# A change to a kernel

A Trainium2 kernel in raw Bass. Each change is traced through the code before it is run; then its result is given, and at the end why.

## The inputs

From the reference program:

~~~python
D_MODEL = 1024
BATCH = 1
SEQ = 256
DEPTH = 1
DEC_BATCH = 8
DEC_SEQ = 16
PAST_LEN = 128
CHUNK = 64
D_MIX = D_MODEL
D_RET = D_MIX // 2
D_CONV = D_MIX - D_RET
N_RET_HEADS = 4
HEAD_DIM = D_RET // N_RET_HEADS
CONV_W = 3
N_EXPERTS = 32
TOP_K = 4
D_FF = D_MODEL
SWIGLU_LIMIT = 7.0
SWIGLU_ALPHA = 1.702
ROPE_BASE = 10000.0
LN_EPS = 1e-5
GN_EPS = 1e-5
MOE_BLOCK = 128
DEEPNORM_ALPHA = (2.0 * DEPTH) ** 0.25
DEEPNORM_BETA = (8.0 * DEPTH) ** -0.25
D_IN_PROJ = 4 * D_RET + 3 * D_CONV
kernel_name = "hybrid_retention_shortconv_moe_step"
_drawn_inputs = setup_inputs
def setup_inputs(seed: int = 0) -> dict:
    key = jax.random.key(seed)
    ks = jax.random.split(key, 24)
    f32 = jnp.float32
    nrm = lambda k, shape, scale: jax.random.normal(k, shape, f32) * scale
    return {
        "x_prompt": nrm(ks[0], (BATCH, SEQ, D_MODEL), 1.0),
        "x_sample": nrm(ks[1], (DEC_BATCH, DEC_SEQ, D_MODEL), 1.0),
        "state_retention": nrm(ks[2], (DEPTH, DEC_BATCH, N_RET_HEADS, HEAD_DIM, HEAD_DIM), 0.3),
        "state_conv": nrm(ks[3], (DEPTH, DEC_BATCH, CONV_W - 1, D_CONV), 1.0),
        "w_in": nrm(ks[4], (DEPTH, D_MODEL, D_IN_PROJ), D_MODEL ** -0.5),
        "beta_ret": 1.0 + nrm(ks[5], (DEPTH, D_RET), 0.02),
        "beta_conv": 1.0 + nrm(ks[6], (DEPTH, D_CONV), 0.02),
        "conv_w": nrm(ks[7], (DEPTH, CONV_W, D_CONV), CONV_W ** -0.5),
        "conv_b": nrm(ks[8], (DEPTH, D_CONV), 0.02),
        "w_out": nrm(ks[9], (DEPTH, D_MIX, D_MODEL), D_MIX ** -0.5 * DEEPNORM_BETA),
        "ln1_g": 1.0 + nrm(ks[10], (DEPTH, D_MODEL), 0.02),
        "ln1_b": nrm(ks[11], (DEPTH, D_MODEL), 0.02),
        "w_router": nrm(ks[12], (DEPTH, D_MODEL, N_EXPERTS), D_MODEL ** -0.5),
        "b_router": nrm(ks[13], (DEPTH, N_EXPERTS), 0.01),
        "w_gu": nrm(ks[14], (DEPTH, N_EXPERTS, D_MODEL, 2 * D_FF), D_MODEL ** -0.5),
        "b_gu": nrm(ks[15], (DEPTH, N_EXPERTS, 2 * D_FF), 0.01),
        "w_down": nrm(ks[16], (DEPTH, N_EXPERTS, D_FF, D_MODEL), D_FF ** -0.5 * DEEPNORM_BETA),
        "b_down": nrm(ks[17], (DEPTH, N_EXPERTS, D_MODEL), 0.01),
        "ln2_g": 1.0 + nrm(ks[18], (DEPTH, D_MODEL), 0.02),
        "ln2_b": nrm(ks[19], (DEPTH, D_MODEL), 0.02),
    }
def setup_inputs(seed=0):
    import zlib
    import numpy as np
    out = dict(_drawn_inputs(seed))
    spreads = {}
    factors = {'beta_ret': 4.618,
     'beta_conv': 3.648,
     'conv_b': 3.727,
     'b_router': 3.477,
     'b_gu': 8.0,
     'b_down': 8.0,
     'ln2_g': 2.895,
     'ln2_b': 2.841}
    for name, (base, spread) in spreads.items():
        noise = np.random.default_rng([zlib.crc32(name.encode()), seed]).standard_normal(out[name].shape)
        drawn = base * np.exp(spread * noise) if base else spread * noise
        out[name] = __import__('jax').numpy.asarray(drawn.astype(out[name].dtype))
    for name, factor in factors.items():
        out[name] = (out[name] * factor).astype(out[name].dtype)
    return out
~~~

## The kernel

This version passes the check below. Parts that the changes do not touch are left out, as marked.

~~~python
import math
from contextlib import ExitStack
import numpy as np
import concourse.bass as bass
from concourse import mybir
F32 = mybir.dt.float32
BF16 = mybir.dt.bfloat16
F32R = mybir.dt.float32r
I32 = mybir.dt.int32
U32 = mybir.dt.uint32
ALU = mybir.AluOpType
ACT = mybir.ActivationFunctionType
AXX = mybir.AxisListType.X
D = 1024
KC = D // 128
SEQ, STREAMS, STEP = 256, 8, 16
PAST = 128
T = SEQ + STREAMS * STEP
NT = T // 128
PT = SEQ // 128
DR = 512
H, HD = 4, 128
DC = 512
CT = DC // 128
# ... lines 25 to 37 left out
RING = 12
WIDE = 16
# ... lines 40 to 51 left out
LATE = tuple(range(WIDE, WIDE + 4))
# ... lines 53 to 91 left out
    same = (p[None, :] // STEP) == (p[:, None] // STEP)
# ... lines 93 to 99 left out
def build(nc, x_tok, x_t, s_ret, conv_in, w_in, w_out, chan, beta_ret, ln1, ln2, w_router, b_router,
          w_gu, b_gu, w_down, b_down, consts, mconsts, dmask, y_out, retp_out, rets_out, conv_out):
    carry = constants()[3]
    es = ExitStack()
    with es:
        def sb(name, shape, dt=F32, ctx=es):
            return ctx.enter_context(nc.sbuf_tensor(name, shape, dt))
        def sem(name):
            return es.enter_context(nc.semaphore(name))
# ... lines 109 to 132 left out
        minus_half = sb("minus_half", [128, H])
        ln1_t = sb("ln1_t", [128, 2, KC])
        ident = cst[:, C_ID:C_ID + 128]
        banks = es.enter_context(nc.psum_tensor("bank", [128, 8, 512], F32))
        bank = [banks[:, i, :] for i in range(8)]
# ... lines 138 to 146 left out
        vv = sb("vv", [128, NT, DR], ctx=mix)
        zu = sb("zu", [128, CT * (ZW + CW)], ctx=mix)
        st0 = sb("st0", [128, H, STREAMS * HD], ctx=mix)
        kk = sb("kk", [128, NT, DR], ctx=mix)
        tmp = sb("tmp", [128, 2, DR], ctx=mix)
# ... lines 152 to 157 left out
        cin = sb("cin", [128, CT, STREAMS, 2], ctx=mix)
        ust = sb("ust", [128, CT, 2 + 2 * STREAMS], ctx=mix)
        gst = sb("gst", [128, NT, H, 6], ctx=mix)
        gmv = sb("gmv", [128, NT, H, 2], ctx=mix)
        gve = sb("gve", [128, NT, H], ctx=mix)
        grs = sb("grs", [128, NT, H], ctx=mix)
# ... lines 164 to 187 left out
        scores = hflat[:, 0:H * 512].rearrange("p (h n) -> p h n", h=H)
        qmask = hflat[:, H * 512:H * 512 + 1024]
# ... lines 190 to 224 left out
        side_again = {j: sem(f"side_again{j}") for j in (LATE[0], LATE[2], LATE[3])}
        piece_used = sem("piece_used")
        first_in = [sem(f"first_in{k}") for k in range(4)]
        xt_in, x_in, cst_in, mcst_in, dm_in, st_in = map(sem, ("xt_in", "x_in", "cst_in", "mcst_in", "dm_in", "st_in"))
        chan_in, bias_in, ln1_in, ln2_in, router_in = map(sem, ("chan_in", "bias_in", "ln1_in", "ln2_in", "router_in"))
        y_stored, retp_stored, conv_stored = map(sem, ("y_stored", "retp_stored", "conv_stored"))
        rets_stored = [sem(f"rets_stored{h}") for h in range(H)]
# ... lines 232 to 234 left out
        bias_split = sem("bias_split")
        x_hi_ready, x_lo_ready, w_hi_ready, w_lo_ready, half_used = map(
            sem, ("x_hi_ready", "x_lo_ready", "w_hi_ready", "w_lo_ready", "half_used"))
        tok_mm, rotated, v_out, g_sig, g_out = map(sem, ("tok_mm", "rotated", "v_out", "g_sig", "g_out"))
        qk_t, qk_t_out = sem("qk_t"), sem("qk_t_out")
        score_mm, score_out = sem("score_mm"), sem("score_out")
        qm_ready, qm_used = sem("qm_ready"), sem("qm_used")
        chan_mm, c_out, u_out, conv_ready = map(sem, ("chan_mm", "c_out", "u_out", "conv_ready"))
        gn_var, gn_rstd, o_free, o_ready_m = map(sem, ("gn_var", "gn_rstd", "o_free", "o_ready_m"))
        kd_ready, stp_mm, stp_out = sem("kd_ready"), sem("stp_mm"), sem("stp_out")
        vm_ready, sts_mm, sts_out = sem("vm_ready"), sem("sts_mm"), sem("sts_out")
        ust_out, tap_ready = sem("ust_out"), sem("tap_ready")
# ... lines 247 to 269 left out
        comb_mm, y_added = sem("comb_mm"), sem("y_added")
        out_ready_v, y_shift, y_scaled, y_gained = map(sem, ("out_ready_v", "y_shift", "y_scaled", "y_gained"))
        y_pool, y_centred, y_done = map(sem, ("y_pool", "y_centred", "y_done"))
        last_banks = (6, 7, 0, 1, 2, 3)
        down_banks = (4, 5)
        comb_banks = (2, 3, 4, 2, 3, 4)
        def mixer_room(i):
            return PARTS + (i - MIX_PIECES) % (RING - PARTS)
        def room(n):
            return ring[:, n, :] if n < RING else old_rooms[:, n - RING, :]
        def out_words(n, c):
            return mixer_room(IN_PIECES + 2 * n + c // 4), slice((c % 4) * 512, (c % 4 + 1) * 512)
# ... lines 282 to 287 left out
        def rooms(n, units):
            r = ring[:, n:n + units, :] if n < RING else old_rooms[:, n - RING:n - RING + units, :]
            return r.rearrange("p a b -> p (a b)")
        mixer_fills = [sum(mixer_room(i) == n for i in range(1, MIX_PIECES)) if n < RING else 0 for n in range(WIDE)]
# ... lines 292 to 303 left out
        runs = [(j, GU_UNITS) for j in range(0, 2 * GU_PIECES, GU_UNITS)] \
# ... lines 305 to 314 left out
        def tok_done(eng, group, t):
            if t < NT - 1:
                eng.wait_ge(tok_mm, (NT - 1) * group + t + 1)
            else:
                eng.wait_ge(piece_used, 2 * (group + 1))
        def chan_done(eng, group, c):
            if c < CT - 1:
                eng.wait_ge(chan_mm, (CT - 1) * (group - 4) + c + 1)
            else:
                eng.wait_ge(piece_used, 2 * (group + 1))
        block = es.enter_context(nc.Block())
        @block.sync
        def _(sp):
# ... lines 328 to 339 left out
            def mixer_piece(i):
                if i >= RING - PARTS:
                    sp.wait_ge(piece_used, i - (RING - PARTS) + 1)
# ... lines 343 to 348 left out
            def load_mixer_tables():
                sp.dma_start(cst[:, :], consts).then_inc(cst_in, 16)
                sp.dma_start(chn[:, :, :], chan).then_inc(chan_in, 16)
                sp.dma_start(btr[:, :], beta_ret).then_inc(chan_in, 16)
                sp.dma_start(cin[:, :, :, :], conv_in).then_inc(chan_in, 16)
                sp.dma_start(dm, dmask).then_inc(dm_in, 16)
            def load_states(*heads):
                for h in heads:
                    sp.dma_start(st0[:, h, :].rearrange("p (b e) -> p b e", b=STREAMS),
                                 s_ret[:, h].rearrange("b d e -> d b e")).then_inc(st_in, 16)
# ... lines 359 to 399 left out
            def aside_pieces(pair, ea, eb):
# ... lines 401 to 405 left out
                for j, units in cycled[:ahead] + aside + cycled[ahead:]:
                    if j == LATE[0]:
                        sp.wait_ge(piece_used, used + LATE[0] + (1 if pair == 1 else 2))
# ... lines 409 to 411 left out
                    elif j == LATE[2]:
                        k = (LATE[2] - LATE[0]) * 256
                        rows = w_down[bass.ds(ea, 1), k:k + 128 * DN_RUN, :].rearrange("e (p k) n -> p e (k n)", p=128)
                        for n, dst in ((0, last_old), (1, in_lnp)):
                            sp.wait_ge(piece_used, used + LATE[n + (1 if pair == 1 else 2)] + 1)
                            sp.dma_start(dst.unsqueeze(1), rows[:, :, n * PW:(n + 1) * PW])\
                                .then_inc(side_again[LATE[n + 2]], 16)
# ... lines 419 to 433 left out
            free = RING - OUT_PIECES
            def first_room(g):
                expert_piece(piece_of[g], 0, 1, room(g % WIDE)).then_inc(slot_full[g % WIDE], 16)
            def first_side(j):
                expert_piece(j, 0, 1, side[j]).then_inc(side_full[j], 16)
            late_rooms = HIGH_ROOMS[0][1:] + HIGH_ROOMS[1]
            for n in range(PARTS, free):
# ... lines 441 to 465 stand in the diff
            sp.wait_ge(h_raw, 2 * NT)
            first_side(LATE[3])
            sp.wait_ge(logit_mm, NT)
            for j in EARLY:
                first_side(j)
            for g in range(WIDE, FIRST_FILLS):
                sp.wait_ge(piece_used, MIX_PIECES + piece_of[g - WIDE] + 1)
                first_room(g)
# ... lines 474 to 498 left out
            sp.wait_ge(conv_stored, 16)
        @block.tensor
        def _(pe):
            def products(i, h, tiles, operands, bank_free=None):
                parts = w_parts[:, (2 * i + h) % PARTS, :, :].rearrange("p s (k n) -> p s k n", n=512)
                for n, (x, w) in enumerate(((x_hi, 0), (x_lo, 0), (x_hi, 1))):
# ... lines 505 to 513 left out
                    for t in range(tiles):
                        if bank_free and n == h == i % 2 == 0:
                            bank_free(t)
                        for k in range(2):
                            c = 4 * (i % 2) + 2 * h + k
                            out, lhs, rhs = operands(t, x[:, c, :], parts[:, w, k, :])
# ... lines 520 to 528 stand in the diff
                            elif h and i % 2:
# ... lines 530 to 538 stand in the diff
            w = room(mixer_room(0)).rearrange("p (k n) -> p k n", n=512)
            for k in range(2):
                pe.wait_ge(first_in[k], 32)
# ... lines 542 to 557 left out
            for n, (src, b) in enumerate(((qo, 0), (qo, 1), (qo, 2), (kk, 7), (kk, 6), (kk, 0))):
                if n == 5:
                    pe.wait_ge(qk_t_out, 1)
                for h in range(H):
                    mm = pe.transpose(bank[b][:, h * 128:(h + 1) * 128],
                                      src[:, n % 3, h * 128:(h + 1) * 128], ident)
                mm.then_inc(qk_t, 1)
            def banks_after_v(c):
                if c < NT:
                    pe.wait_ge(v_out, c + 1)
                else:
                    pe.wait_ge(qk_t_out, 5)
            chan_proj(4, banks_after_v)
            pe.wait_ge(qk_t_out, 6)
            for h, b in enumerate((0, 1, 2, 7)):
                pe.matmul(bank[b][:, 0:256], kT[:, h, 0:128], qT[:, h, 0:256], start=True, stop=True)
# ... lines 574 to 622 stand in the diff
                pe.wait_ge(mixed_hi_ready, c + 1)
                pe.wait_ge(out_hi_ready, c + 1)
                pe.wait_ge(out_lo_ready[0], c + 1)
                for t in range(NT):
                    if c == 0:
                        pe.wait_ge(o_t_out, t + 1)
                    out, x = bank[mix_banks[t][0]][:, :], mixed_hi[:, c, t * 128:(t + 1) * 128]
                    pe.matmul(out, x, out_hi(0, c), start=(c == 0), stop=False)
                    pe.matmul(out, x, out_lo(0, c), start=False, stop=False)
            def out_low(c):
                pe.wait_ge(mixed_lo_ready, c + 1)
                for t in range(NT):
                    mm = pe.matmul(bank[mix_banks[t][0]][:, :], mixed_lo[:, c, t * 128:(t + 1) * 128], out_hi(0, c),
                                   start=False, stop=(c == KC - 1))
                    if c >= KC - 2 and t == NT - 1:
                        mm.then_inc(piece_used, 1)
                    elif c == KC - 1:
                        mm.then_inc(mix_low_mm, 1)
            def wout(t, chunks):
                for c in chunks:
                    x_h, x_l = mixed_hi[:, c, t * 128:(t + 1) * 128], mixed_lo[:, c, t * 128:(t + 1) * 128]
                    out = bank[mix_banks[t][1]][:, :]
                    if t == 0:
                        pe.wait_ge(out_hi_ready, KC + c + 1)
                    pe.matmul(out, x_h, out_hi(1, c), start=(c == 0), stop=False)
                    if t == 0:
                        pe.wait_ge(out_lo_ready[1], c + 1)
                    pe.matmul(out, x_h, out_lo(1, c), start=False, stop=False)
                    mm = pe.matmul(out, x_l, out_hi(1, c), start=False, stop=(c == KC - 1))
                if t == NT - 1:
                    mm.then_inc(piece_used, 1)
                elif c == KC - 1:
                    mm.then_inc(mix_mm, 1)
# ... lines 656 to 687 left out
            def gather_first(t, chunks):
                pe.wait_ge(norm_ready, 2 * t + 2)
                for c in chunks:
                    mm = pe.matmul(bank[6 + c // 4][:, (c % 4) * 128:(c % 4 + 1) * 128],
                                   hid[:, t, c * 128:(c + 1) * 128], onehot[:, t, :],
                                   start=(t == 0 and c % 4 == 0), stop=(t == NT - 1), skip_group_check=True)
                    if t == NT - 1 and c % 4 == 3:
                        mm.then_inc(half_gathered, 1)
            def gate_up_bias(a):
                for n in range(2):
# ... lines 698 to 721 stand in the diff
                wout(t, range(4, KC))
            def keep_busy(columns):
                pe.matmul(bank[1][:, 0:columns], ident, cst[:, 0:columns], start=True, stop=True)
# ... lines 725 to 786 left out
            def gates():
                for t in range(NT):
                    pe.matmul(bank[5][:, T:T + 2], onehot[:, t, :], gate_2[:, t, :], start=(t == 0), stop=(t == NT - 1),
                              skip_group_check=True)
# ... lines 791 to 943 left out
        def _(act):
# ... lines 945 to 947 left out
            def high_parts(*halves):
                for n in halves:
                    i, h = n // 2, n % 2
                    if i:
                        mixer_wait(act, i)
                        if h:
                            act.wait_ge(piece_used, i)
                            act.wait_ge(w_lo_ready, n - 2)
                        elif i > 1:
                            act.wait_ge(half_used, i - 1)
                            act.wait_ge(w_lo_ready, n - 2)
                    w = room(mixer_room(i))[:, h * (PW // 2):(h + 1) * (PW // 2)]
                    act.copy(w_parts[:, n % PARTS, 0, :], w).then_inc(w_hi_ready, 1)
            for k in range(KC):
# ... lines 962 to 965 left out
                act.copy(x_hi[:, k, :], x_landed[:, k, :]).then_inc(x_hi_ready, 1)
# ... lines 967 to 972 left out
            high_parts(14, 15, 16)
            for t in range(NT):
                tok_done(act, 3, t)
                act.copy(vv[:, t, :], bank[3 + t][:, :]).then_inc(v_out, 1)
            for n, (dst, b) in enumerate(((qT, 0), (qT, 1), (qT, 2), (kT, 7), (kT, 6), (kT, 0))):
                act.wait_ge(qk_t, n + 1)
                act.copy(dst[:, :, (n % 3) * 128:(n % 3 + 1) * 128],
                         bank[b][:, :].rearrange("p (h n) -> p h n", h=H)).then_inc(qk_t_out, 1)
                if n == 2:
                    high_parts(17)
            high_parts(18, 19, 20)
            act.wait_ge(bias_split, 1)
            for c in range(CT):
                chan_done(act, 4, c)
                act.copy(z[:, c, 0:T], bank[3 + c][:, 0:T]).then_inc(c_out, 1)
            def out_high_parts(n, chunks):
                for c in chunks:
                    if c % 4 == 0:
# ... lines 991 to 1014 stand in the diff
            act.dma_start(xy[:, :, :], x_tok.rearrange("(t p) n -> p t n", p=128)).then_inc(x_in, 16)
            act.wait_ge(chan_in, 48)
            for h, b in enumerate((0, 7, 2, 1)):
                act.wait_ge(o_t, h + 1)
                act.activation(qkt[:, h, :], bank[b][:, 0:T], ACT.Copy, scale=btr[:, h:h + 1])\
                    .then_inc(o_t_out, 1)
                act.wait_ge(o_t_out, h + 1)
                act.copy(mixed_hi[:, h, :], qkt[:, h, :]).then_inc(mixed_hi_ready, 1)
            for c in range(CT):
# ... lines 1024 to 1037 stand in the diff
            act_banks = ((0, 1), (7, 3), (2, 4))
            def copy_h_t(t, n):
                act.wait_ge(h_t, 2 * t + n + 1)
                act.copy(xt[:, 4 * n:4 * n + 4, t * 128:(t + 1) * 128],
                         bank[act_banks[t][n]][:, :].rearrange("p (k n) -> p k n", k=4)).then_inc(h_t_out, 1)
            for t in range(NT):
                copy_h_t(t, 0)
                copy_h_t(t, 1)
            for t in range(NT):
                act.wait_ge(row_shift, t + 1)
                for n in range(2):
                    o = slice(n * 512, (n + 1) * 512)
# ... lines 1050 to 1059 left out
            def copy_gates(n):
                act.wait_ge(gt_mm, n)
                act.copy(gt[:, :], bank[5][:, 0:T])
                for a in range(2):
                    r = slice(64 * a, 64 * a + 64)
                    act.copy(gate_s[r, :], bank[5][r, T + a:T + a + 1]).then_inc(gt_ready, 1)
# ... lines 1066 to 1072 left out
            def pair(p, first=False, last=False):
                copy_gates(p + 1)
                for a in range(2):
# ... lines 1076 to 1078 left out
                    act.copy(act_t[:, a, :, :].rearrange("p k n -> p (k n)"), bank[5][:, :]).then_inc(act_t_ready, 1)
                    if first and a == 0:
                        act.wait_ge(r_t, 1)
                        act.copy(tr[:, 0, :], bank[6][0:E, 0:T]).then_inc(r_t_out, 1)
                        act.copy(tr[:, 1, :], bank[7][0:E, 0:T]).then_inc(r_t_out, 1)
# ... lines 1084 to 1111 left out
        def _(pool):
            pool.memset(minus_half[:, :], -0.5).then_inc(pool_ready, 1)
            pool.wait_ge(pool_ready, 1)
            def low_parts(*halves):
                for n in halves:
                    i, h = n // 2, n % 2
                    pool.wait_ge(w_hi_ready, n)
                    w = room(mixer_room(i))[:, h * (PW // 2):(h + 1) * (PW // 2)]
                    pool.tensor_tensor(w_parts[:, n % PARTS, 1, :], w, w_parts[:, n % PARTS, 0, :].bitcast(F32),
                                       ALU.subtract).then_inc(w_lo_ready, 1)
            low_parts(*range(1, 8))
# ... lines 1123 to 1133 stand in the diff
            def row_rstd(t):
                pool.wait_ge(ln_var, t + 1)
                n = t % NT
                pool.tensor_tensor(rstd[:, n:n + 1], veps[:, n:n + 1], minus_half[:, 0:1], ALU.pow)\
                    .then_inc(ln_rstd, 1)
            pool.wait_ge(cst_in, 16)
            pool.wait_ge(v_out, NT)
# ... lines 1141 to 1146 stand in the diff
            for n in range(2):
                pool.tensor_tensor(wr_parts[:, :, n, :], wr[:, :, :], ln1_t[:, n, :].unsqueeze(2)
                                   .to_broadcast([128, KC, E]), ALU.mult).then_inc(wr_ready, 1)
# ... lines 1150 to 1153 left out
            for n in range(2):
                pool.wait_ge(y_scaled, n + 1)
                o = slice(n * 512, (n + 1) * 512)
                pool.tensor_tensor(xy[:, 0, o], xy[:, 0, o], lnp[:, 0, o], ALU.mult).then_inc(y_gained, 1)
                row_rstd(NT + 1 + n)
                pool.wait_ge(y_gained, n + 1)
                pool.tensor_tensor(xy[:, 0, o], xy[:, 0, o], lnp[:, 1, o], ALU.add).then_inc(y_pool, 1)
        @block.vector
        def _(dve):
# ... lines 1163 to 1167 left out
            dve.memset(tmp[:, 0, 0:256], 0.0).then_inc(zeros_ready, 1)
# ... lines 1169 to 1192 left out
            for t in range(NT):
                dve.wait_ge(g_sig, t + 1)
                dve.tensor_tensor(gg[:, t, :], gg[:, t, :], bank[t][:, :], ALU.mult).then_inc(g_out, 1)
            dve.wait_ge(bias_in, 96)
            link(dve.tensor_copy(biasp[:, :], bias32))
            for n in (1, 2):
                for m in range(n, 3):
                    r = slice(E * m, E * (m + 1))
                    ins = dve.tensor_tensor(bias32[r, :], bias32[r, :], biasp[r, :], ALU.subtract)
                    link(ins)
                    ins = dve.tensor_copy(biasp[r, :], bias32[r, :])
                    if n < m:
                        link(ins)
            ins.then_inc(bias_split, 1)
            dve.wait_ge(dm_in, 16)
            dve.wait_ge(pool_ready, 2)
            for h, b in enumerate((0, 1, 2, 7)):
                dve.wait_ge(score_mm, h + 1)
                dve.tensor_tensor(scores[:, h, :], bank[b][:, :], dm[:, h * 512:(h + 1) * 512], ALU.mult)\
                    .then_inc(score_out, 1)
            def q_slabs(h):
                flat = qmask[:, h * 256:(h + 1) * 256]
                for_b = bass.AP(tensor=flat.tensor, offset=flat.offset,
                                ap=[list(flat.ap[0]), [64, STREAMS // 2], [32 + STEP, 2], [1, STEP]])
                dve.tensor_tensor(for_b, qT[:, h, SEQ:].rearrange("p (j r i) -> p j r i", r=2, i=STEP),
                                  mcst[:, M_QD + h * STEP:M_QD + (h + 1) * STEP].unsqueeze(1).unsqueeze(1)
                                  .to_broadcast([128, STREAMS // 2, 2, STEP]), ALU.mult).then_inc(qm_ready, 1)
            for h in range(H):
                q_slabs(h)
            def out_low_parts(n, chunks):
                for c in chunks:
                    dve.wait_ge(out_hi_ready, KC * n + c + 1)
# ... lines 1225 to 1247 stand in the diff
                                        kk[:, t, :].rearrange("p (h d) -> p h d", h=H),
# ... lines 1249 to 1254 stand in the diff
                    ins = dve.bn_stats(gst[:, t, h, :], bank[t][:, h * 128:(h + 1) * 128])
                link(ins)
                for h in range(H):
                    ins = dve.bn_aggr(gmv[:, t, h, :], gst[:, t, h, :])
                link(ins)
                dve.tensor_scalar_add(gve[:, t, :], gmv[:, t, :, 1], EPS).then_inc(gn_var, 1)
            for t in range(NT):
                dve.wait_ge(gn_rstd, t + 1)
                for h in range(H):
# ... lines 1264 to 1271 stand in the diff
                    link(ins)
                for c in range(CT):
                    ins = dve.scalar_tensor_tensor(z[:, c, :], u[:, c, tap:tap + ZW], chn[:, c, tap:tap + 1],
                                             z[:, c, :], ALU.mult, ALU.add)
            link(ins)
            for c in range(CT):
                chan_done(dve, 6, c)
                b = bank[3 + c]
                dve.scalar_tensor_tensor(qkt[:, H + c, 0:SEQ], b[:, 0:SEQ], chn[:, c, 4:5], z[:, c, 0:SEQ],
                                         ALU.mult, ALU.mult)
                zs = z[:, c, SEQ + 2:SEQ + 2 + (STREAMS - 1) * (STEP + 2) + STEP]
                zs = bass.AP(tensor=zs.tensor, offset=zs.offset,
                             ap=[list(zs.ap[0]), [STEP + 2, STREAMS], [1, STEP]])
# ... lines 1285 to 1296 stand in the diff
            mix_banks = ((0, 1), (7, 3), (2, 4))
            def mixed_low(*chunks):
                for c in chunks:
                    dve.wait_ge(mixed_hi_ready, c + 1)
                    dve.tensor_tensor(mixed_lo[:, c, :], qkt[:, c, :], mixed_hi[:, c, :].bitcast(F32), ALU.subtract)\
                        .then_inc(mixed_lo_ready, 1)
            def residual(t, n):
                b, o = bank[mix_banks[t][n]], slice(n * 512, (n + 1) * 512)
# ... lines 1305 to 1308 left out
                dve.scalar_tensor_tensor(hid[:, t, o], xy[:, t, o], ALPHA, b[:, :], ALU.mult, ALU.add)\
# ... lines 1310 to 1314 left out
            def logit_offset(t):
# ... lines 1316 to 1319 left out
                dve.scalar_tensor_tensor(lg[:, t, :], wr_sum[:, 0, :], shift[:, t:t + 1], wr_sum[:, 1, :],
                                         ALU.mult, ALU.add).then_inc(row_off, 1)
# ... lines 1322 to 1340 left out
            def choose(t):
                dve.wait_ge(logit_mm, t + 1)
                dve.scalar_tensor_tensor(lg[:, t, :], bank[(5, 6, 5)[t]][:, 0:E], rstd[:, t:t + 1], lg[:, t, :],
                                         ALU.mult, ALU.add).then_inc(lg_out, 1)
                dve.wait_ge(lg_out, t + 1)
                link(dve.max(m8[:, t, :], lg[:, t, :]))
                dve.tensor_scalar(nm1[:, t:t + 1], m8[:, t, 0:1], -1.0, None, ALU.mult).then_inc(nm_ready, 1)
# ... lines 1348 to 1360 left out
            def first_pair_slots(t0, t1):
                dve.wait_ge(rank_mm, t1)
                n = t1 - t0
                link(dve.scalar_tensor_tensor(rank_all[:, t0:t1, 0:E], bank[3][:, t0 * E:t1 * E]
                                              .rearrange("p (t e) -> p t e", t=n), 1.0, msk[:, t0:t1, :],
                                              ALU.add, ALU.mult))
# ... lines 1367 to 1373 left out
                                .to_broadcast([3 * E, 2, SLOTS])).then_inc(sel_ready, 1)
            def down_rows_of(n):
# ... lines 1376 to 1389 stand in the diff
            router_sums()
            for t in range(NT):
# ... lines 1392 to 1409 left out
            for c in range(4, KC):
                dve.tensor_scalar(xg[:, c, :], bank[7][:, (c - 4) * 128:(c - 3) * 128], ln1_t[:, 0, c:c + 1],
                                  ln1_t[:, 1, c:c + 1], ALU.mult, ALU.add).then_inc(first_xg_v, 1)
# ... lines 1413 to 1459 left out
            def low_outputs(p, last=False):
                dve.wait_ge(gt_ready, 2 * p + 2)
                for hf in range(2):
# ... lines 1463 to 1469 left out
                    dve.scalar_tensor_tensor(oo_lo[:, hf, :], oo_raw[:, hf, :], gate_s[:, 0:1],
                                             oo_hi[:, hf, :].bitcast(F32), ALU.mult, ALU.subtract).then_inc(oo_lo_ready, 1)
            def add_outputs(p, first):
                for i in range(2 * NT):
# ... lines 1474 to 1476 left out
                    if first:
                        dve.wait_ge(h_ready, NT)
                        dve.scalar_tensor_tensor(xy[:, t, o], hid[:, t, o], ALPHA, bank[comb_banks[i]][:, :],
                                                 ALU.mult, ALU.add).then_inc(y_added, 1)
# ... lines 1481 to 1483 left out
            def pair(p, first=False, second=False, last=False):
# ... lines 1485 to 1490 left out
                for a in range(2):
# ... lines 1492 to 1502 left out
                    dve.tensor_tensor(act_h[:, a, :], up_c[:, :], sig[:, :], ALU.mult).then_inc(act_ready, 1)
# ... lines 1504 to 1540 left out
            def centre(t):
                for n in range(2):
                    b = bank[last_banks[2 * t + n]]
                    dve.scalar_tensor_tensor(b[:, :], b[:, :], mv[:, t, 0:1], lnp[:, 0, n * 512:(n + 1) * 512],
                                             ALU.subtract, ALU.mult).then_inc(y_centred, 1)
            def finish(t):
                dve.wait_ge(ln_rstd, NT + t + 1)
                for n in range(2):
                    o = slice(n * 512, (n + 1) * 512)
                    dve.wait_ge(y_centred, 2 * (t - 1) + n + 1)
                    dve.scalar_tensor_tensor(xy[:, t, o], bank[last_banks[2 * t + n]][:, :], rstd[:, t:t + 1],
                                             lnp[:, 1, o], ALU.mult, ALU.add).then_inc(y_done, 1)
# ... lines 1553 to 1593 left out
~~~

## The check

Each version is built for the chip and then run in the instruction-level simulator with its race detector on. The run must end, and the outputs must be finite and agree with the reference within bounds. A version can fail by a data race, a semaphore race, a deadlock, NaN or inf, wrong values, a read of memory that it has not written, or a refusal by the build. The simulator fills memory that was never written with NaN and refuses most reads of bytes that still belong to an earlier tile.

## Change 1, to the kernel above

~~~diff
--- before.py
+++ after.py
@@ -441,25 +441,24 @@
                 if n not in late_rooms:
                     sp.wait_ge(piece_used, MIX_PIECES - RING + n + 1)
                     first_room(n)
+            for h in range(H - 1):
+                sp.wait_ge(rets_stored[h], 16)
+            first_room(RING + 2)
+            sp.wait_ge(rets_stored[H - 1], 16)
+            sp.wait_ge(retp_stored, 16)
+            first_room(RING + 3)
+            first_side(LATE[1])
             sp.wait_ge(o_t_out, H)
             first_side(LATE[0])
             sp.wait_ge(conv_ready, CT)
             first_room(RING)
-            sp.wait_ge(rets_stored[0], 16)
             first_room(RING + 1)
             sp.wait_ge(piece_used, IN_PIECES + 2)
             for n in HIGH_ROOMS[0][1:] + (free, free + 1):
                 first_room(n)
-            sp.wait_ge(rets_stored[1], 16)
-            sp.wait_ge(rets_stored[2], 16)
-            first_room(RING + 2)
             sp.wait_ge(piece_used, IN_PIECES + 3)
             first_room(HIGH_ROOMS[1][0])
             first_room(free + 2)
-            sp.wait_ge(rets_stored[3], 16)
-            sp.wait_ge(retp_stored, 16)
-            first_room(RING + 3)
-            first_side(LATE[1])
             sp.wait_ge(piece_used, MIX_PIECES)
             first_room(HIGH_ROOMS[1][1])
             first_room(free + 3)
@@ -520,9 +519,11 @@
                             mm = pe.matmul(out, lhs, rhs, start=(n == 0 and c == 0), stop=(n == 2 and c == KC - 1))
                         if n == 2:
                             yield t, mm
-            def proj(group, tiles, done, operands, bank_free=None):
+            def proj(group, tiles, done, operands, bank_free=None, between=None):
                 for i in (2 * group, 2 * group + 1):
                     for h in range(2):
+                        if between and (i % 2, h) in between:
+                            between[i % 2, h]()
                         for t, mm in products(i, h, tiles, operands, bank_free):
                             if t == tiles - 1:
                                 mm.then_inc(piece_used if h else half_used, 1)
@@ -530,9 +531,9 @@
                                 mm.then_inc(done, 1)
             def tok_proj(group, banks):
                 proj(group, NT, tok_mm, lambda t, x, w: (bank[banks[t]][:, :], x[:, t * 128:(t + 1) * 128], w))
-            def chan_proj(group, bank_free=None):
+            def chan_proj(group, bank_free=None, between=None):
                 proj(group, CT, chan_mm, lambda c, x, w: (bank[3 + c][:, 0:T], w[:, c * 128:(c + 1) * 128], x),
-                     bank_free)
+                     bank_free, between)
             pe.wait_ge(zeros_ready, 1)
             for n in range(4):
                 pe.matmul(bank[7][:, 0:256], tmp[:, 0, 0:128], tmp[:, 0, 0:256], start=True, stop=True)
@@ -574,49 +575,57 @@
                 pe.matmul(bank[b][:, 256:384], kT[:, h, 128:256], qT[:, h, 128:256], start=True, stop=True)
                 pe.matmul(bank[b][:, 384:512], kT[:, h, 256:384], qT[:, h, 256:384], start=True, stop=True)\
                     .then_inc(score_mm, 1)
+            def retention():
+                pe.wait_ge(score_out, H)
+                pe.wait_ge(st_in, 16 * H)
+                for h in range(H):
+                    o = slice(h * 128, (h + 1) * 128)
+                    s = scores[:, h, :]
+                    pe.matmul(bank[0][:, o], s[:, 0:128], vv[:, 0, o], start=True, stop=True)
+                    pe.matmul(bank[1][:, o], s[:, 128:256], vv[:, 0, o], start=True, stop=False)
+                    pe.matmul(bank[1][:, o], s[:, 256:384], vv[:, 1, o], start=False, stop=True)
+                    pe.matmul(bank[2][:, o], s[:, 384:512], vv[:, 2, o], start=True, stop=False, skip_group_check=True)
+                    pe.wait_ge(qm_ready, h + 1)
+                    for r in range(2):
+                        for j in range(4):
+                            b = 2 * j + r
+                            mm = pe.matmul(bank[2][32 * j:32 * j + 32, o],
+                                           qmask[:, (8 * h + b) * 32:(8 * h + b + 1) * 32],
+                                           st0[:, h, b * HD:(b + 1) * HD], start=False, stop=(r == 1),
+                                           skip_group_check=True)
+                    mm.then_inc(qm_used, 1)
+                pe.wait_ge(kd_ready, 1)
+                for h in range(H):
+                    o = slice(h * 128, (h + 1) * 128)
+                    pe.matmul(bank[7][:, o], kk[:, 0, o], vv[:, 0, o], start=True, stop=False)
+                    mm = pe.matmul(bank[7][:, o], kk[:, 1, o], vv[:, 1, o], start=False, stop=True)
+                mm.then_inc(stp_mm, 1)
+            def streams(h):
+                for q in range(4):
+                    r = slice(32 * q, 32 * q + 32)
+                    b = (0, 1, 2, 7)[2 * (h % 2) + q // 2]
+                    mm = pe.matmul(bank[b][:, (q % 2) * 256:(q % 2 + 1) * 256], kk[r, 2, h * 128:(h + 1) * 128],
+                                   tmp[r, :, h * 128:(h + 1) * 128], start=True, stop=True, skip_group_check=True)
+                mm.then_inc(sts_mm, 1)
+            def first_streams():
+                pe.wait_ge(vm_ready, 2)
+                pe.wait_ge(o_free, 2)
+                streams(0)
+                pe.wait_ge(o_free, NT)
+                pe.wait_ge(stp_out, 1)
+                streams(1)
             pe.wait_ge(c_out, CT)
-            chan_proj(5)
-            pe.wait_ge(score_out, H)
-            pe.wait_ge(st_in, 16 * H)
-            for h in range(H):
-                o = slice(h * 128, (h + 1) * 128)
-                s = scores[:, h, :]
-                mm = pe.matmul(bank[0][:, o], s[:, 0:128], vv[:, 0, o], start=True, stop=True)
-                pe.matmul(bank[1][:, o], s[:, 128:256], vv[:, 0, o], start=True, stop=False)
-                pe.matmul(bank[1][:, o], s[:, 256:384], vv[:, 1, o], start=False, stop=True)
-                pe.matmul(bank[2][:, o], s[:, 384:512], vv[:, 2, o], start=True, stop=False, skip_group_check=True)
-                pe.wait_ge(qm_ready, h + 1)
-                for r in range(2):
-                    for j in range(4):
-                        b = 2 * j + r
-                        mm = pe.matmul(bank[2][32 * j:32 * j + 32, o], qmask[:, (8 * h + b) * 32:(8 * h + b + 1) * 32],
-                                       st0[:, h, b * HD:(b + 1) * HD], start=False, stop=(r == 1),
-                                       skip_group_check=True)
-                mm.then_inc(qm_used, 1)
-            pe.wait_ge(kd_ready, 1)
-            for h in range(H):
-                o = slice(h * 128, (h + 1) * 128)
-                pe.matmul(bank[7][:, o], kk[:, 0, o], vv[:, 0, o], start=True, stop=False)
-                mm = pe.matmul(bank[7][:, o], kk[:, 1, o], vv[:, 1, o], start=False, stop=True)
-            mm.then_inc(stp_mm, 1)
-            pe.wait_ge(u_out, CT)
-            chan_proj(6)
+            chan_proj(5, None, {(0, 1): retention, (1, 1): first_streams})
+            for h in (2, 3):
+                pe.wait_ge(sts_out, h - 1)
+                streams(h)
+            chan_proj(6, lambda c: pe.wait_ge(u_out, c + 1))
             pe.wait_ge(o_ready_m, NT)
-            pe.wait_ge(stp_out, 1)
+            pe.wait_ge(sts_out, H)
             for h, b in enumerate((0, 7, 2, 1)):
                 for t in range(NT):
                     mm = pe.transpose(bank[b][:, t * 128:(t + 1) * 128], qo[:, t, h * 128:(h + 1) * 128], ident)
                 mm.then_inc(o_t, 1)
-            def streams(h):
-                if h == 0:
-                    pe.wait_ge(vm_ready, 2)
-                else:
-                    pe.wait_ge(sts_out, h)
-                for q in range(4):
-                    r = slice(32 * q, 32 * q + 32)
-                    mm = pe.matmul(bank[3 + q][:, (h % 2) * 256:(h % 2 + 1) * 256], kk[r, 2, h * 128:(h + 1) * 128],
-                                   tmp[r, :, h * 128:(h + 1) * 128], start=True, stop=True, skip_group_check=True)
-                mm.then_inc(sts_mm, 1)
             mix_banks = ((0, 1), (7, 3), (2, 4))
             tr_banks = (0, 1)
             def out_high(c):
@@ -698,24 +707,11 @@
                     for hf in range(2):
                         pe.matmul(bank[2 * a + n][64 * hf:64 * hf + 64, :], sel[:, a, :],
                                   biasp[:, n * FF + hf * 512:n * FF + (hf + 1) * 512], start=True, stop=False)
-            for c in range(H):
+            for c in range(KC):
                 out_high(c)
-            pe.wait_ge(conv_ready, CT)
-            streams(0)
-            for c in range(H, H + 2):
-                out_high(c)
-            streams(1)
-            for c in range(H + 2, KC):
-                out_high(c)
-            streams(2)
-            for c in range(H):
+            for c in range(KC):
                 out_low(c)
-            streams(3)
-            for c in range(H, KC):
-                out_low(c)
-            wout(0, range(4))
-            pe.wait_ge(sts_out, H)
-            for t in range(1, NT):
+            for t in range(NT):
                 wout(t, range(4))
             router_sums()
             for t in range(NT):
@@ -991,24 +987,34 @@
                         mixer_wait(act, IN_PIECES + 2 * n + c // 4)
                     r, o = out_words(n, c)
                     act.copy(out_hi(n, c), room(r)[:, o]).then_inc(out_hi_ready, 1)
+            def store_states(*heads):
+                for h in heads:
+                    act.wait_ge(sts_out, h + 1)
+                    act.dma_start(rets_out[:, h].rearrange("b d e -> d b e"),
+                                  st0[:, h, :].rearrange("p (b e) -> p b e", b=STREAMS)).then_inc(rets_stored[h], 16)
             high_parts(21)
             act.wait_ge(score_out, H)
             out_high_parts(0, range(4))
-            high_parts(22, 23, 24, 25)
+            high_parts(22)
             act.wait_ge(stp_mm, 1)
             act.wait_ge(qk_t_out, 6)
             act.copy(kk[:, 0, :], bank[7][:, :]).then_inc(stp_out, 1)
             act.wait_ge(stp_out, 1)
             act.dma_start(retp_out.rearrange("h d e -> d h e"), kk[:, 0, :].rearrange("p (h e) -> p h e", h=H))\
                 .then_inc(retp_stored, 16)
-            act.wait_ge(ust_out, 2)
-            act.dma_start(conv_out, ust[:, :, :]).then_inc(conv_stored, 16)
+            high_parts(23, 24)
+            store_states(0, 1)
+            high_parts(25)
             act.wait_ge(u_out, CT)
             act.wait_ge(chan_in, 48)
             for c in range(CT):
                 act.activation(z[:, c, :], u[:, c, 0:ZW], ACT.Identity, scale=chn[:, c, 0:1], bias=chn[:, c, 3:4])\
                     .then_inc(tap_ready, 1)
-            high_parts(26, 27)
+            store_states(2, 3)
+            high_parts(26)
+            act.wait_ge(ust_out, 2)
+            act.dma_start(conv_out, ust[:, :, :]).then_inc(conv_stored, 16)
+            high_parts(27)
             act.wait_ge(piece_used, IN_PIECES - 1)
             out_high_parts(0, range(4, KC))
             act.wait_ge(piece_used, IN_PIECES)
@@ -1024,14 +1030,6 @@
                 act.wait_ge(conv_ready, c + 1)
                 act.copy(mixed_hi[:, H + c, :], qkt[:, H + c, :]).then_inc(mixed_hi_ready, 1)
             out_high_parts(1, range(KC))
-            def store_states(h):
-                act.wait_ge(sts_out, h + 1)
-                act.dma_start(rets_out[:, h].rearrange("b d e -> d b e"),
-                              st0[:, h, :].rearrange("p (b e) -> p b e", b=STREAMS)).then_inc(rets_stored[h], 16)
-            store_states(0)
-            store_states(1)
-            store_states(2)
-            store_states(3)
             act.wait_ge(piece_used, IN_PIECES + 2)
             for n in range(2):
                 act.dma_start(lnp[:, n, :], ln1[n:n + 1, :].to_broadcast([128, D])).then_inc(ln1_in, 16)
@@ -1123,11 +1121,7 @@
             pool.wait_ge(x_lo_ready, KC)
             pool.wait_ge(piece_used, 1)
             pool.memset(qmask, 0.0).then_inc(pool_ready, 1)
-            low_parts(*range(8, 26))
-            for t in range(NT):
-                pool.wait_ge(gn_var, t + 1)
-                pool.tensor_tensor(grs[:, t, :], gve[:, t, :], minus_half[:, 0:H], ALU.pow).then_inc(gn_rstd, 1)
-            low_parts(26, 27)
+            low_parts(*range(8, 23))
             def v_streams(i):
                 pool.tensor_tensor(tmp[:, i, :], vv[:, 2, :], cst[:, C_BM + i:C_BM + i + 1].to_broadcast([128, DR]),
                                    ALU.mult).then_inc(vm_ready, 1)
@@ -1141,6 +1135,10 @@
             pool.wait_ge(rotated, 2 * NT)
             for i in range(2):
                 v_streams(i)
+            for t in range(NT):
+                pool.wait_ge(gn_var, t + 1)
+                pool.tensor_tensor(grs[:, t, :], gve[:, t, :], minus_half[:, 0:H], ALU.pow).then_inc(gn_rstd, 1)
+            low_parts(*range(23, 28))
             pool.wait_ge(router_in, 32)
             pool.wait_ge(ln1_t_in, 32)
             pool.wait_ge(o_ready_m, NT)
@@ -1225,23 +1223,6 @@
                     r, o = out_words(n, c)
                     dve.tensor_tensor(out_lo(n, c), room(r)[:, o], out_hi(n, c).bitcast(F32), ALU.subtract)\
                         .then_inc(out_lo_ready[n], 1)
-            out_low_parts(0, range(4))
-            dve.wait_ge(chan_in, 48)
-            dve.wait_ge(bias_split, 1)
-            sview = u[:, :, SEQ + 2:].rearrange("p c (b i) -> p c b i", b=STREAMS)
-            dve.memset(u[:, :, 0:2], 0.0)
-            dve.tensor_copy(sview[:, :, :, 0:2], cin[:, :, :, :])
-            for c in range(CT):
-                chan_done(dve, 5, c)
-                b = bank[3 + c]
-                dve.tensor_tensor(u[:, c, 2:SEQ + 2], b[:, 0:SEQ], z[:, c, 0:SEQ], ALU.mult)
-                dve.tensor_tensor(sview[:, c, :, 2:], b[:, SEQ:T].rearrange("p (b i) -> p b i", b=STREAMS),
-                                  z[:, c, SEQ:T].rearrange("p (b i) -> p b i", b=STREAMS), ALU.mult)\
-                    .then_inc(u_out, 1)
-            dve.wait_ge(u_out, CT)
-            dve.tensor_copy(ust[:, :, 0:2], u[:, :, SEQ:SEQ + 2]).then_inc(ust_out, 1)
-            dve.tensor_copy(ust[:, :, 2:].rearrange("p c (b r) -> p c b r", r=2), sview[:, :, :, STEP:])\
-                .then_inc(ust_out, 1)
             dve.wait_ge(qk_t_out, 6)
             for t in range(NT):
                 ins = dve.tensor_tensor(kk[:, t, :].rearrange("p (h d) -> p h d", h=H),
@@ -1249,6 +1230,12 @@
                                         mcst[:, M_KD + t * H:M_KD + (t + 1) * H].unsqueeze(2)
                                         .to_broadcast([128, H, HD]), ALU.mult)
             ins.then_inc(kd_ready, 1)
+            out_low_parts(0, range(4))
+            dve.wait_ge(chan_in, 48)
+            dve.wait_ge(bias_split, 1)
+            sview = u[:, :, SEQ + 2:].rearrange("p c (b i) -> p c b i", b=STREAMS)
+            dve.memset(u[:, :, 0:2], 0.0)
+            dve.tensor_copy(sview[:, :, :, 0:2], cin[:, :, :, :])
             dve.wait_ge(qm_used, H)
             for t in range(NT):
                 for h in range(H):
@@ -1264,8 +1251,32 @@
                     ins = dve.tensor_scalar(qo[:, t, h * 128:(h + 1) * 128], bank[t][:, h * 128:(h + 1) * 128],
                                             gmv[:, t, h, 0:1], grs[:, t, h:h + 1], ALU.subtract, ALU.mult)
                 ins.then_inc(o_free, 1)
+            def gate_rows(t):
                 dve.wait_ge(o_free, t + 1)
                 dve.tensor_tensor(qo[:, t, :], qo[:, t, :], gg[:, t, :], ALU.mult).then_inc(o_ready_m, 1)
+            def new_states(h):
+                dve.wait_ge(sts_mm, h + 1)
+                own = st0[:, h, :].rearrange("p (b n) -> p b n", b=2)
+                new = banks[:, 2:8:5, :] if h % 2 else banks[:, 0:2, :]
+                dve.scalar_tensor_tensor(own, own, float(carry[h]), new, ALU.mult, ALU.add).then_inc(sts_out, 1)
+            gate_rows(0)
+            new_states(0)
+            new_states(1)
+            for c in range(CT):
+                chan_done(dve, 5, c)
+                b = bank[3 + c]
+                dve.tensor_tensor(u[:, c, 2:SEQ + 2], b[:, 0:SEQ], z[:, c, 0:SEQ], ALU.mult)
+                dve.tensor_tensor(sview[:, c, :, 2:], b[:, SEQ:T].rearrange("p (b i) -> p b i", b=STREAMS),
+                                  z[:, c, SEQ:T].rearrange("p (b i) -> p b i", b=STREAMS), ALU.mult)\
+                    .then_inc(u_out, 1)
+            new_states(2)
+            new_states(3)
+            gate_rows(1)
+            gate_rows(2)
+            dve.wait_ge(u_out, CT)
+            dve.tensor_copy(ust[:, :, 0:2], u[:, :, SEQ:SEQ + 2]).then_inc(ust_out, 1)
+            dve.tensor_copy(ust[:, :, 2:].rearrange("p c (b r) -> p c b r", r=2), sview[:, :, :, STEP:])\
+                .then_inc(ust_out, 1)
             dve.wait_ge(tap_ready, CT)
             for tap in (1, 2):
                 if tap > 1:
@@ -1285,12 +1296,6 @@
                 dve.scalar_tensor_tensor(qkt[:, H + c, SEQ:T].rearrange("p (b i) -> p b i", b=STREAMS),
                                          b[:, SEQ:T].rearrange("p (b i) -> p b i", b=STREAMS), chn[:, c, 4:5],
                                          zs, ALU.mult, ALU.mult).then_inc(conv_ready, 1)
-            dve.wait_ge(st_in, 16 * H)
-            def new_states(h):
-                dve.wait_ge(sts_mm, h + 1)
-                own = st0[:, h, :].rearrange("p (q n) -> p q n", q=4)
-                dve.scalar_tensor_tensor(own, own, float(carry[h]), banks[:, 3:7, (h % 2) * 256:(h % 2 + 1) * 256],
-                                         ALU.mult, ALU.add).then_inc(sts_out, 1)
             def row_stats(t, count):
                 link(dve.bn_aggr(mv[:, t, :], stat[:, t, :, :].rearrange("p a b -> p (a b)")))
                 dve.tensor_scalar_add(veps[:, t:t + 1], mv[:, t, 1:2], EPS).then_inc(ln_var, 1)
@@ -1376,14 +1381,8 @@
                 dve.tensor_copy(sel_down[:, :, :], sel_all[:, bass.ds(2 * n, 2)].unsqueeze(2)
                                 .to_broadcast([3 * E, 2, SLOTS])).then_inc(sel_down_ready, 1)
             out_low_parts(0, range(4, KC))
-            new_states(0)
-            mixed_low(*range(H))
-            new_states(1)
-            mixed_low(*range(H, KC))
-            new_states(2)
-            out_low_parts(1, range(3))
-            new_states(3)
-            out_low_parts(1, range(3, KC))
+            mixed_low(*range(KC))
+            out_low_parts(1, range(KC))
             dve.wait_ge(x_in, 16)
             dve.wait_ge(router_in, 32)
             link(dve.memset(ones, 1.0))
~~~

### Trace

1. The diff, hunk by hunk.
 - SP: `first_room(RING + 2)`, `first_room(RING + 3)` and `first_side(LATE[1])` move ahead of the `o_t_out`, `conv_ready` and late `piece_used` waits. All the `rets_stored` waits and `retp_stored` move ahead too.
 - PE `proj`/`chan_proj`: a `between` hook before a half.
 - PE body: `retention` runs before half (10,1) and `first_streams` before half (11,1). Heads 2 and 3 of `streams` run before `chan_proj(6)`, which now waits on `u_out` bank by bank. `streams` uses banks 0, 1, 2, 7 in place of 3 to 6. The transposes wait `sts_out` H.
 - PE output projection: stream calls and their waits removed.
 - ACT: `high_parts`, `store_states` and the conv store reordered.
 - Pool: low halves split at 23, with `v_streams` and `gn_rstd` between them.
 - DVE: `kd_ready` earlier, `u` after the normalisation, `new_states` earlier over bank pairs, `gate_rows` split out, the `st_in` wait removed.

2. Can the first hook hang? `proj` for group 5 runs i = 10, 11. Half 20 runs, then `retention` waits `score_out` 4, `st_in` 64, `qm_ready` and `kd_ready`. DVE emits `kd_ready` after the query slabs and `qk_t_out` 6, and needs nothing from half 21. The SP mixer wait is `piece_used >= i - (RING - PARTS) + 1`. The `n % PARTS` slots with the `n - 2` reuse waits are consistent with PARTS = 2. For i = 17 the wait is then 8, below the 10 pieces already used, so it cannot hold back a state load queued behind it. `kd_ready` closes the hook.

3. Does the second hook hang?
 - ACT makes high halves 21 and 22. Half 22 needs `half_used` 10 and `w_lo_ready` 20, and half 20 is used before `retention`. ACT then waits `stp_mm`, which `retention` gives, copies bank 7 and gives `stp_out`.
 - Pool makes low halves through 22, then `v_streams` gives `vm_ready` 2, then Pool waits `gn_var`.
 - DVE waits `out_hi_ready` up to 4, which ACT gives before its `stp_mm` wait. It then waits `qm_used` 4, gives `gn_var`, receives `gn_rstd` and gives `o_free` 1, 2, 3.
 - `first_streams` thus has `vm_ready` 2, `o_free` 3 and `stp_out` 1 without half 23. High half 23 needs `piece_used` 11, given by half 21. Low half 23 follows `gn_rstd`.

 No cycle forms.

4. The rest of the chain. ACT makes high 24 after `half_used` 11, then `store_states(0, 1)` needs `sts_out` 2. DVE reaches that after `gate_rows(0)`, from `sts_mm` 1 and 2, both given before half (11,1). DVE then takes group 5: `chan_mm` 4, 5, 6, and `piece_used` 12 for the last bank. PE issues streams 2 and 3 after `sts_out` 1 and 2. DVE reaches `new_states(2)` and `new_states(3)` after `u_out` 4. High 26 needs `half_used` 12 from half 24, whose high and low parts are made before `store_states(2, 3)`. High 27 follows `piece_used` 13. This also runs through.

5. Are bank reuses between engines ordered? `streams(0)` writes banks 0 and 1 after `o_free` 2, the last DVE reads of token tiles 0 and 1. `streams(1)` writes banks 2 and 7 after `o_free` 3 and `stp_out`. `streams(2)` waits `sts_out` 1 and `streams(3)` waits 2. The transposes wait `sts_out` 4. For group 6, `bank_free` is called at n = h = i % 2 = 0, so bank 3+c waits `u_out` c+1. `wout(0)` writes bank 1 only after `out_high` has waited all `mixed_hi_ready`, hence `o_t_out` 4. Each cross-engine handover has its wait.

6. Does the new state layout agree? For even h, q = 0, 1, 2, 3 goes to bank 0 columns 0:256, bank 0 columns 256:512, bank 1 columns 0:256 and bank 1 columns 256:512. `banks[:, 0:2, :]` is [128, 2, 512], and `own` is 1024 words as [128, 2, 512], in the same q order. For odd h, `2:8:5` selects 2 and 7, again in q order. DVE takes one PSUM tensor and one SBUF tensor, which is legal. The dropped `st_in` wait is covered: PE waited `st_in` 64, and DVE waits `qm_used` and `sts_mm`.

7. Are two matmuls of one `streams` call compatible? The operands are `kk[r, 2, ...]` and `tmp[r, ...]` with `r = slice(32 * q, 32 * q + 32)`. For q = 0 the contraction lies on partitions 0 to 31, row tile 0. For q = 1 it lies on 32 to 63, row tile 1. Each writes 128 output partitions, so all four quadrants. The line `b = (0, 1, 2, 7)[2 * (h % 2) + q // 2]` gives both of them bank 0 for h = 0. The next two, row tiles 2 and 3, share bank 1. For h = 1 the pairs share banks 2 and 7. The removed line used `bank[3 + q]`, one bank per row tile.

8. Do disjoint columns or queue order save this? The Trainium skill's "PSUM — Partial Sum Buffer" page states that different row tiles may not access one PSUM bank at the same time, that software must synchronise them, and that such writes in one bank × quadrant raised a collision. Its "TensorE: Matmul & The Clock Gate" page states that matmuls in different row groups run concurrently, starting about 4 ns apart. Start and end stay in program order, which does not keep the streaming periods apart. Between q = 0 and q = 1 there is no wait, only the next loop trip, and each streams 256 columns. The columns 0:256 and 256:512 differ, but the bank and quadrants are the same. The question closes against the change. `start=True` clearing the bank's bits does no harm, since each matmul is a whole group.

9. Does `retention` have the same fault? Its bank 2 writes use `bank[2][32 * j:32 * j + 32, o]` with full 128-row operands. Those are column tiles on disjoint partitions, which the skill allows in one bank. That place closes.

10. SP loads. `first_room(RING + 2)` follows stores 0 to 2 and `first_room(RING + 3)` follows store 3 and `retp_stored`. Reads of `kk` and `tmp` by streams precede `sts_mm`, then `sts_out` and the stores. `first_side(LATE[1])` has lost its place behind `o_t_out` and `conv_ready`. The lines placing `side` are left out, so whether it overlaps `qo`, `u` or `z` cannot be settled, and no finding is made.

11. Remaining places. `z` is rewritten by ACT after `u_out` 4. The conv store follows `ust_out` 2. `kk[:, 0, :]` is overwritten after `stp_mm`. `qo` is gated after `o_free`, and the transposes wait `o_ready_m` 3. Each closes on its printed wait.

12. Weighing. The semaphore graph has no cycle, and values and layout agree. The first fault met is in `streams(0)`: row tiles 0 and 1 write bank 0 with nothing separating them, repeated for every pair and head. The forecast is a PSUM bank conflict. The doubt is whether the check models conflicts inside the one TensorE queue. The unseen overlap of `side[LATE[1]]` ranks second and would also be a race.

Verdict before the run: it fails with a data race (chance of passing: 45 in 100).

### Result

The version failed with a data race.

~~~text
PsumBankConflict: PSUM bank conflict (core 0): PE WRITE(bank) and the earlier PE WRITE(bank) both use PSUM bank 0, partitions 0-31, and nothing orders them: the earlier instruction is PE instruction #541 and engine PE is only synchronized with PE instructions through #484. PSUM collision: two Tensor Engine matmuls from different row tiles (stationary operands at SBUF partitions 0 and 32, tiling mode 32x128) write the same PSUM bank quadrant (partitions 0-127 and 0-127) without ordering. The PE array runs different row tiles of one tiling mode concurrently; on trn2 this is NRT error 1004 (PSUM_COLLISION) at 4 or more fp32 columns per matmul and silently wrong sums at 1-2 columns.
Prior Instruction I-1401 :  PE Matmult wait:S[o_free]>=2 out=[dt.float32@bank_set:[[4096, 128], [1, 256]]] in=[dt.float32@tmp_set:[[1024, 32], [512, 2], [1, 128]], dt.float32@kk_set+1024:[[1536, 32], [1, 128]]] start_tensor_calc=True stop_tensor_calc=True tile_size=(32, 128) tile_position=(0, 0) 
Current Instruction I-1402 :  PE Matmult out=[dt.float32@bank_set+256:[[4096, 128], [1, 256]]] in=[dt.float32@tmp_set+32768:[[1024, 32], [512, 2], [1, 128]], dt.float32@kk_set+50176:[[1536, 32], [1, 128]]] start_tensor_calc=True stop_tensor_calc=True tile_size=(32, 128) tile_position=(32, 0) 
~~~

## Trying a fix

Step 7 found this fault. I-1401 is q = 0 of `streams(0)`, at `tile_position=(0, 0)`; I-1402 is q = 1, at `tile_position=(32, 0)`, output offset 256. Both write bank 0. A repair must restore one bank per row tile, with heads handed over through `sts_out`.

~~~diff
--- before.py
+++ after.py
@@ -604,19 +604,19 @@
                 for q in range(4):
                     r = slice(32 * q, 32 * q + 32)
-                    b = (0, 1, 2, 7)[2 * (h % 2) + q // 2]
-                    mm = pe.matmul(bank[b][:, (q % 2) * 256:(q % 2 + 1) * 256], kk[r, 2, h * 128:(h + 1) * 128],
+                    b = (0, 1, 2, 7)[q]
+                    mm = pe.matmul(bank[b][:, (h % 2) * 256:(h % 2 + 1) * 256], kk[r, 2, h * 128:(h + 1) * 128],
                                    tmp[r, :, h * 128:(h + 1) * 128], start=True, stop=True, skip_group_check=True)
                 mm.then_inc(sts_mm, 1)
             def first_streams():
                 pe.wait_ge(vm_ready, 2)
-                pe.wait_ge(o_free, 2)
-                streams(0)
                 pe.wait_ge(o_free, NT)
                 pe.wait_ge(stp_out, 1)
+                streams(0)
+                pe.wait_ge(sts_out, 1)
                 streams(1)
             pe.wait_ge(c_out, CT)
             chan_proj(5, None, {(0, 1): retention, (1, 1): first_streams})
             for h in (2, 3):
-                pe.wait_ge(sts_out, h - 1)
+                pe.wait_ge(sts_out, h)
                 streams(h)
             chan_proj(6, lambda c: pe.wait_ge(u_out, c + 1))
@@ -1257,7 +1257,10 @@
             def new_states(h):
                 dve.wait_ge(sts_mm, h + 1)
-                own = st0[:, h, :].rearrange("p (b n) -> p b n", b=2)
-                new = banks[:, 2:8:5, :] if h % 2 else banks[:, 0:2, :]
-                dve.scalar_tensor_tensor(own, own, float(carry[h]), new, ALU.mult, ALU.add).then_inc(sts_out, 1)
+                own = st0[:, h, :].rearrange("p (q n) -> p q n", q=4)
+                o = slice((h % 2) * 256, (h % 2 + 1) * 256)
+                dve.scalar_tensor_tensor(own[:, 0:3, :], own[:, 0:3, :], float(carry[h]), banks[:, 0:3, o],
+                                         ALU.mult, ALU.add)
+                dve.scalar_tensor_tensor(own[:, 3, :], own[:, 3, :], float(carry[h]), banks[:, 7, o],
+                                         ALU.mult, ALU.add).then_inc(sts_out, 1)
             gate_rows(0)
             new_states(0)
~~~

Row tiles 0 to 3 now keep to banks 0, 1, 2 and 7, and each head waits until DVE has read the one before. The added `sts_out` 1 wait needs only `gate_rows(0)` and `sts_mm` 1, so no cycle forms. DVE reads 3 × 256 and 256 words in q order, with the increment on the last instruction. The main doubt is a fault the early stop hid, such as the earlier load of `side[LATE[1]]`. Chance of passing: 74 in 100.

The patched version passed the check.

The run confirms that one bank per row tile, 0, 1, 2 and 7, with the `sts_out` handovers, passes; the patched version was not run on a chip. It cures the fault and gives up `streams(0)` before `o_free` 3 and `stp_out`, and each head's overlap with DVE's read of the last. "A repair must restore one bank per row tile" is too strong: a wait between row tiles would also order them. No hunk was tested alone.

## Why change 1 failed

Two matmuls from different row tiles of one tiling mode may not write one bank × quadrant unordered. The rule comes from the Trainium skill's "PSUM — Partial Sum Buffer" page and from the message. Before the change `bank[3 + q]` gave each row tile its own bank. A chip would be harmed: the page measured error 1004 at 4 or more columns, and here there are 256.

The trace in hindsight. The forecast of a PSUM bank conflict was right. Steps 7 and 8 decided it and hold, and step 12 named the reported pair. Step 2 inferred that PARTS is 2, since its value is not printed. The failing run settles the doubt in step 12: the checker does model conflicts inside the TensorE queue. Step 10 left `side[LATE[1]]` open because the lines placing `side` are left out. The patched version keeps that earlier load and passed, so the check found no fault in it there.

To carry over. When a change moves matmuls whose operands start at partitions 0, 32, 64 and 96 to other PSUM banks, list the row tile and bank of each and check that no two unordered row tiles of one tiling mode write one bank quadrant, even at disjoint columns.
